# A change to a kernel

A Trainium2 kernel in Tile for eight cores. Each change is traced through the code before it is run; then its result is given, and at the end why.

## The inputs

From the reference program:

~~~python
D_MODEL = 1024
BATCH = 1
SEQ = 1024
DEPTH = 1
CHUNK = 64
D_MIX = D_MODEL
NORM_EPS = 1e-5
GLA_HEADS = 4
GLA_WIDTH = 3 * D_MIX // 8
GLA_DV = GLA_WIDTH // GLA_HEADS
GLA_DK = GLA_DV // 2
GLA_GATE_RANK = 16
GLA_GATE_TEMP = 16.0
RET_HEADS = 4
RET_WIDTH = 3 * D_MIX // 8
RET_DV = RET_WIDTH // RET_HEADS
RET_DK = RET_DV // 2
ROPE_BASE = 10000.0
S5_WIDTH = D_MIX - GLA_WIDTH - RET_WIDTH
S5_GROUP_DIM = 16
S5_GROUPS = S5_WIDTH // S5_GROUP_DIM
S5_STATE = 64
N_EXPERTS = 32
TOP_K = 4
D_FF = D_MODEL
SWIGLU_LIMIT = 7.0
SWIGLU_ALPHA = 1.702
EXPERT_BLOCK = 128
IN_SIZES = (GLA_HEADS * GLA_DK, GLA_HEADS * GLA_DK, GLA_WIDTH, GLA_WIDTH, GLA_GATE_RANK,
            RET_HEADS * RET_DK, RET_HEADS * RET_DK, RET_WIDTH, RET_WIDTH, S5_WIDTH)
IN_COLS = sum(IN_SIZES)
kernel_name = 'hybrid_gla_retnet_s5_moe_adaln'
_first_inputs = setup_float32
_narrow_inputs = setup_float32
~~~

## The kernel

This version passes the check below. Parts that the changes do not touch are left out, as marked.

~~~python
import math
import numpy as np
import concourse.bass as bass
import concourse.tile as tile
from concourse import mybir
from concourse.libnrt import TRN2_NUM_CORES_PER_NODE, PhysicalAddress
from concourse.replica_groups import get_dma_mask_from_physical, logical_to_physical_core_id
F32 = mybir.dt.float32
BF = mybir.dt.bfloat16
I32 = mybir.dt.int32
U32 = mybir.dt.uint32
ALU = mybir.AluOpType
ACTF = mybir.ActivationFunctionType
AX = mybir.AxisListType
GROUPS = [list(range(8))]
DBG = None
CAP = 256
NB = CAP // 128
# ... lines 19 to 32 left out
def _const_tables():
# ... lines 34 to 37 left out
    for r in range(8):
        ang = (r * 128 + t)[:, None] * inv[None, :].astype(np.float32).astype(np.float64)
        c, s = np.cos(ang), np.sin(ang)
# ... lines 41 to 54 left out
        for pr in range(2):
            for hh in range(2):
                w = np.where(n >= 0, np.exp(lg[pr * 2 + hh] * 128.0 * (n + 1)), 0.0)
                core[r, 64 * hh:64 * hh + 64, 784 + pr * 8:792 + pr * 8] = w
# ... lines 59 to 62 left out
    def put(name, arr):
        arr = np.broadcast_to(np.asarray(arr, np.float64), (128, np.asarray(arr).shape[1]))
        cols[name] = (sum(p.shape[1] for p in parts), arr.shape[1])
        parts.append(arr)
# ... lines 67 to 70 left out
    put("ustrict", (k < m).astype(float))
# ... lines 72 to 77 left out
    put("iota", 1 + np.arange(CAP)[None, :].astype(float))
# ... lines 79 to 81 left out
def kernel(tc, ins, outs):
# ... lines 83 to 87 left out
    V, S, G, T = nc.vector, nc.scalar, nc.gpsimd, nc.tensor
# ... lines 89 to 94 left out
    with es:
        big = es.enter_context(tc.sbuf_pool(name="big", bufs=1))
        cp = es.enter_context(tc.sbuf_pool(name="cst", bufs=1))
# ... lines 98 to 102 left out
        def psum(shape, dt=F32):
            state["n"] += 1
            return ps.tile(shape, dt, name=f"ps{state['n']}", tag="ps")
        def bt(name, shape, dt, off):
            return big.tile(shape, dt, name=name, offset=off)
        def warm(n):
            p = psum([128, 512])
            for _ in range(n):
                T.matmul(p[:], identb[:], wide, start=True, stop=True)
# ... lines 112 to 116 left out
            def tile(self, shape, dt, name):
                return mxp.tile(shape, dt, name=name)
        mx = _Mix()
        WM = 106752
        regions = {
            "ang": UP[1], "rot2": UP[1] + 8192, "COS": UP[1] + 16384, "SIN": UP[1] + 20480,
            "TC": UP[1] + 24576, "TS": UP[1] + 28672, "eB": DN[1], "zc": DN[1], "zs": DN[1] + 4096,
            "Bw": DN[1] + 8192,
# ... lines 125 to 135 left out
        def heavy_dma(out_ap, in_ap, after=None):
            i = nc.sync.dma_start(out=out_ap, in_=in_ap)
            sync = mybir.DependencyInfo(mybir.DependencyClass.Sync, mybir.DependencyReason.DATA)
            if len(heavy) >= 2:
                tc.add_manual_dep(i.ins, heavy[-2].ins.name, sync, reason="two weight pieces in flight")
            if after is not None:
                tc.add_manual_dep(i.ins, after.ins.name, sync, reason="the exchange goes first")
            heavy.append(i)
        mod = cp.tile([128, 8, 6], F32, name="mod")
        mod_cc = tc.collective(replica_groups=GROUPS, shared_outs=[mod[:]], sems=1)
        cc = mod_cc.__enter__()
        cst = cp.tile([128, cst_np.shape[1]], F32, name="cst")
        w_in_t = bt("w_in_t", [128, 8, 2576], BF, 65536)
        w_mod_t = bt("w_mod_t", [128, 8, 768], BF, WM)
        w_mod_d = ins["w_mod"][0].rearrange("(k p) c -> p k c", p=128)
# ... lines 151 to 153 left out
        x_t = cp.tile([128, 1024], BF, name="x_t")
        vload(nc.sync, vrA, 0, [("c", ins["c"], 8)])
        nc.scalar.dma_start(out=cst[:, 0:256], in_=cst_dram[:, 0:256])
        nc.sync.dma_start(out=w_mod_t[:, 0:4, :], in_=w_mod_d[:, 0:4, :])
        nc.scalar.dma_start(out=ldt[:], in_=ins["s5_log_dt"][:, :].rearrange("o g -> g o"))
        nc.sync.dma_start(out=areb[:], in_=ins["s5_a_re"][0])
        nc.sync.dma_start(out=aimb[:], in_=ins["s5_a_im"][0])
        nc.sync.dma_start(out=w_mod_t[:, 4:8, :], in_=w_mod_d[:, 4:8, :])
        vload(nc.sync, vrA, 8, [("bmod", ins["b_mod"], 6), ("n1", ins["norm1_w"], 8), ("n2", ins["norm2_w"], 8)])
        nc.sync.dma_start(out=x_t[:], in_=ins["x"][0])
        nc.sync.dma_start(out=cst[:, 256:], in_=cst_dram[:, 256:])
        def C(name):
            o, n = CC[name]
            return cst[:, o:o + n]
        core_t = bt("core_t", [128, 800], F32, 125504)
        nc.gpsimd.dma_start(out=core_t[:], in_=core_dram[bass.ds(pid, 1), :, :].rearrange("o p f -> (o p) f"))
        bx = mx.tile([128, 16, 16], BF, name="bx")
        by = mx.tile([128, 16, 16], BF, name="by")
        bre = ins["s5_b_re"][0].rearrange("g p h -> p g h")
        bim = ins["s5_b_im"][0].rearrange("g p h -> p g h")
        nc.gpsimd.dma_start(out=bx[0:64], in_=bre)
        nc.gpsimd.dma_start(out=bx[64:128], in_=bim)
        nc.gpsimd.dma_start(out=by[0:64], in_=bim)
        nc.gpsimd.dma_start(out=by[64:128], in_=bre)
        a2 = mx.tile([17, 192], BF, name="a2")
        crow = mx.tile([128, 2, 2, 64], BF, name="crow")
        cre = ins["s5_c_re"][0].rearrange("(b g) h p -> (g h) b p", b=2)
        cim = ins["s5_c_im"][0].rearrange("(b g) h p -> (g h) b p", b=2)
# ... lines 182 to 189 stand in the diff
            src = ins["w_up"][0, e].rearrange("(k p) c -> p k c", p=128)
            for q in range(4):
                heavy_dma(wup[e][:, 2 * q:2 * q + 2, :], src[:, 2 * q:2 * q + 2, :], after)
                after = None
        def load_dn(e, off, after=None):
            wdn[e] = bt(f"wdn{e}", [128, 8, 1024], BF, off)
            src = ins["w_down"][0, e].rearrange("(k p) c -> p k c", p=128)
            for q in range(2):
                heavy_dma(wdn[e][:, 4 * q:4 * q + 4, :], src[:, 4 * q:4 * q + 4, :], after)
                after = None
        identb = cp.tile([128, 128], BF, name="identb")
        V.tensor_copy(identb[:], C("ident"))
        identf = C("ident")
        wide = identb[:].unsqueeze(1).to_broadcast([128, 4, 128])
        epst = cp.tile([128, 1], F32, name="epst")
        V.memset(epst[:], EPS)
        def rstd_of(dst, ss, n, width):
            tmp = cp.tile([128, width], F32, name=f"rt{state['n']}", tag=f"rstd{width}")
            state["n"] += 1
            S.activation(tmp[:], ss, ACTF.Ln, bias=epst[:], scale=1.0 / n)
            S.activation(dst, tmp[:], ACTF.Exp, scale=-0.5)
        hpi = cp.tile([128, 1], F32, name="hpi")
# ... lines 212 to 214 left out
        S.activation(dt[:], ldt[:], ACTF.Exp)
        S.preload_act_table_set("silu_and_others")
        vc_ps = psum([128, 8], BF)
        T.transpose(vc_ps[:], vrA[0:8, :], identb[0:8, 0:8])
        vtc = mx.tile([128, 8], F32, name="vtc")
        V.tensor_copy(vtc[:], vc_ps[:])
        cond = mx.tile([128, 8], F32, name="cond")
        S.activation(cond[:], vtc[:], ACTF.Silu)
# ... lines 223 to 228 stand in the diff
            V.tensor_scalar(par[:, 1, hlf, :], aimb[:], dt[:], 1.0 / TWO_PI, ALU.mult, ALU.mult)
            V.tensor_copy(par[:, 2, hlf, :], areb[:])
            V.tensor_copy(par[:, 3, hlf, :], aimb[:])
        par_ps = psum([128, 4, 16])
        for i in range(4):
            T.transpose(par_ps[:, i, :], par[:, i, :, :].rearrange("g c p -> g (c p)"), identf[0:16, 0:16])
# ... lines 235 to 237 left out
        full = [128, 16, 128]
        tp1 = C("tp1")
        tA = bt("tA", full, F32, regions["ang"])
        tI = bt("tI", full, I32, regions["rot2"])
        COS = bt("COS", full, BF, regions["COS"])
        SIN = bt("SIN", full, BF, regions["SIN"])
        eB = bt("eB", full, BF, regions["eB"])
        nv = core_t[:, 768:776]
        msk = core_t[:, 776:784]
        sm = mx.tile([128, 16, 9], F32, name="sm")
        smi = mx.tile([128, 16, 9], I32, name="smi")
        sm2 = mx.tile([128, 16, 9], F32, name="sm2")
        ssin = mx.tile([128, 16, 9], F32, name="ssin")
        scos = mx.tile([128, 16, 9], F32, name="scos")
        sexp = mx.tile([128, 16, 9], F32, name="sexp")
        bsh = [128, 16, 8]
        SC = 1 - 1e-6
        V.tensor_tensor(sm[:, :, 0:8], tau.unsqueeze(2).to_broadcast(bsh), nv.unsqueeze(1).to_broadcast(bsh), ALU.mult)
        V.tensor_copy(sm[:, :, 8], tau)
        V.tensor_copy(smi[:], sm[:])
        V.tensor_tensor(sm[:], sm[:], smi[:], ALU.subtract)
        V.tensor_tensor(sm2[:, :, 0:8], al.unsqueeze(2).to_broadcast(bsh), nv.unsqueeze(1).to_broadcast(bsh), ALU.mult)
        V.tensor_copy(sm2[:, :, 8], al)
        S.activation(ssin[:], sm[:], ACTF.Sin, scale=TWO_PI * SC)
# ... lines 262 to 285 stand in the diff
        V.tensor_scalar(xn[:], x_t[:], rs1[:], None, ALU.mult)
# ... lines 287 to 312 stand in the diff
        def proj(lo, n):
            p = psum([128, n])
            for k in range(8):
                T.matmul(p[:], hT[:, k, :], w_in_t[:, k, lo:lo + n], start=(k == 0), stop=(k == 7))
            return p
        def projT(lo, n):
            p = psum([n, 128])
            for k in range(8):
                T.matmul(p[:], w_in_t[:, k, lo:lo + n], hT[:, k, :], start=(k == 0), stop=(k == 7))
            return p
# ... lines 323 to 337 stand in the diff
        rho = sexp[:, :, 8]
        V.tensor_tensor(wt[:, 0], rho, scos[:, :, 8], ALU.mult)
        V.tensor_tensor(wt[:, 1], rho, ssin[:, :, 8], ALU.mult)
        V.tensor_tensor(wt[:, 2], ar, ar, ALU.mult)
        V.tensor_scalar(wt[:, 0], wt[:, 0], -1.0, None, ALU.add)
# ... lines 343 to 351 left out
        V.tensor_tensor(wt[:, 4], wt[:, 4], wt[:, 8], ALU.subtract)
# ... lines 353 to 361 left out
        for v, (i1, i2) in enumerate([(3, 6), (4, 7)]):
            V.tensor_tensor(bta[v][:], bx[:], wt[:, i1].unsqueeze(2).to_broadcast(b16), ALU.mult)
            G.tensor_tensor(btb[v][:], by[:], wt[:, i2].unsqueeze(2).to_broadcast(b16), ALU.mult)
            V.tensor_tensor(bb[:, v], bta[v][:], btb[v][:], ALU.add)
        bT_ps = psum([128, 4, 128], BF)
        for v in range(2):
            for hf in range(2):
                T.transpose(bT_ps[:, v * 2 + hf, :], bb[:, v, 8 * hf:8 * hf + 8, :].rearrange("p g h -> p (g h)"), identb[:])
        Bw = bt("Bw", [128, 2, 2, 2, 128], BF, regions["Bw"])
        glm = C("glmask")
        for v in range(2):
# ... lines 373 to 395 stand in the diff
        at = mx.tile([8, 128], F32, name="at")
# ... lines 397 to 406 stand in the diff
        def quad(t, j):
            return t[:].rearrange("p (b j e) t -> p b j e t", b=2, j=4)[:, :, j]
        def s5_mm(j):
            b1 = psum([128, 2, 2, 128])
            b2 = psum([128, 2, 2, 128])
            rr = slice(32 * j, 32 * j + 32)
            for v, b in ((0, b1), (1, b2)):
                for hf in range(2):
                    for e in range(2):
                        T.matmul(b[:, hf, e, :], Bw[rr, v, hf, e, :], uT[rr, hf, :], start=True, stop=True, tile_position=(32 * j, 0))
            return b1, b2
        def s5_rot(j, b):
            V.tensor_tensor(quad(rot, j), b[0][:], quad(COS, j), ALU.mult)
            V.tensor_tensor(quad(rot2, j), b[1][:], quad(SIN, j), ALU.mult)
            G.tensor_tensor(quad(rot, j), quad(rot, j), quad(rot2, j), ALU.add)
# ... lines 422 to 434 stand in the diff
            V.tensor_tensor(rt2[:, :, t, :], rv4[:, :, 1 - t, :], RS[:, :, t, :], ALU.mult)
        G.tensor_tensor(
            QK[:, 2:4, :, 0:48].rearrange("p a h c -> p (a h) c"),
            rt1[:].rearrange("p h t c -> p h (t c)"), rt2[:].rearrange("p h t c -> p h (t c)"), ALU.add)
        V.scalar_tensor_tensor(la[:, :, 0:48], z_ps[:].rearrange(z4, h=4), 0.0, zt[:].rearrange(z4, h=4), ALU.min, ALU.subtract)
# ... lines 440 to 445 stand in the diff
        qk_ps = proj(0, 384)
        c_ps = psum([128, 256])
        T.matmul(c_ps[:], C("tri"), laf, start=True, stop=True)
        e_ps = psum([128, 2, 2])
        for pr in range(2):
            T.matmul(e_ps[:, pr, :], laf[:, 128 * pr:128 * pr + 128], C("ends"), start=True, stop=True)
        E1 = bt("E1", [128, 4, 64], F32, DN[1] + 6144)
        E2 = bt("E2", [128, 4, 64], F32, DN[1] + 7168)
        S.activation(E2[:], c_ps[:].rearrange(z4, h=4), ACTF.Exp, scale=-1.0)
# ... lines 455 to 464 stand in the diff
        s5_scan(0)
        vproj(1, 1552)
        s5_rot(2, bq[2])
        bq.append(s5_mm(3))
        V.scalar_tensor_tensor(QK[:, 0, :, 0:48], qk_ps[:, 0:192].rearrange(z4, h=4), 48 ** -0.5, E1[:, :, 0:48], ALU.mult, ALU.mult)
# ... lines 470 to 472 left out
        QKf = QK[:].rearrange("p a h c -> p (a h c)")
        d_ps = psum([128, 4, 96])
        for pr in range(4):
            for hh in range(2):
                kk = QKf[:, 128 * ki[pr] + 64 * hh:128 * ki[pr] + 64 * hh + 64]
                T.matmul(d_ps[64 * hh:64 * hh + 64, pr, :], kk, v_bf[:, pr * 2 + hh, :], start=True, stop=True)
        s5_rot(3, bq[3])
        pay = mx.tile([128, PAY], F32, name="pay")
        payb = pay[:, 0:192].bitcast(BF)
        for pr in range(2):
            S.activation(payb[:, 96 * pr:96 * pr + 96], d_ps[:, pr, :], ACTF.Copy, scale=emd[:, pr, 1:2])
        S.activation(payb[:, 192:384], d_ps[:, 2:4, :].rearrange("p a c -> p (a c)"), ACTF.Copy)
        G.tensor_tensor(pay[:, 192:194], emd[:, :, 0], emd[:, :, 1], ALU.mult)
        qkT_ps = psum([128, 8, 128], BF)
        for i in range(8):
            T.transpose(qkT_ps[:, i, :], QKf[:, 128 * i:128 * i + 128], identb[:])
        qkT = mx.tile([128, 8, 128], BF, name="qkT")
        S.activation(qkT[:], qkT_ps[:], ACTF.Copy)
# ... lines 491 to 495 left out
        g_ps = [proj(lo, 384) for lo in (768, 1936)]
        sc_ps = []
        for hh in range(2):
            p = psum([128, 4, 128])
            rr = slice(64 * hh, 64 * hh + 64)
            for pr in range(4):
                T.matmul(p[:, pr, :], qkT[rr, ki[pr], :], qkT[rr, qi[pr], :], start=True, stop=True)
            sc_ps.append(p)
        xe_ps = psum([128, 16])
# ... lines 505 to 510 stand in the diff
        G.tensor_scalar(cneg[:, 1, :, 0, :], crow[:, :, 1, :], -1.0, None, ALU.mult)
        G.tensor_scalar(cneg[:, 1, :, 1, :], crow[:, :, 0, :], -1.0, None, ALU.mult)
        G.memset(Cw[:], 0.0)
        PQ = mx.tile([128, 2, 16, 8], F32, name="PQ")
        G.tensor_tensor(sm2[:, :, 0:8], sexp[:, :, 0:8], msk.unsqueeze(1).to_broadcast(bsh), ALU.mult)
# ... lines 516 to 527 stand in the diff
        nc.sync.dma_start(out=g1b[:], in_=gd[16:24, :].rearrange("a b -> (a b)").partition_broadcast(128))
        w_out_t = bt("w_out_t", [128, 8, 1024], BF, DN[0])
# ... lines 530 to 540 stand in the diff
        for g in range(16):
            S.activation(eB[:, g, :], tp1, ACTF.Exp, scale=al[:, g:g + 1])
        S.preload_act_table_set("silu_and_others")
        zc = bt("zc", full, BF, regions["ang"])
        zs = bt("zs", full, BF, regions["ang"] + 4096)
        V.tensor_tensor(zc[:], zsc[:], COS[:], ALU.mult)
        V.tensor_tensor(zs[:], zsc[:], SIN[:], ALU.mult)
        gs = bt("gs", [128, 768], F32, regions["Bw"] + 2048)
# ... lines 549 to 551 left out
        PT = bt("PT", [128, 2, 4, 128], BF, regions["Bw"] + 5120)
        causal = C("causal")
        for hh in range(2):
            V.scalar_tensor_tensor(PT[:, hh], sc_ps[hh][:], 3.0e38, causal.unsqueeze(1).to_broadcast([128, 4, 128]), ALU.min, ALU.mult)
        vtB_ps = psum([128, NVB], BF)
        T.transpose(vtB_ps[:], vrB[:], identb[0:NVB, 0:NVB])
        cT_ps = psum([128, 4, 128], BF)
        for v in range(2):
            for hf in range(2):
                T.transpose(cT_ps[:, v * 2 + hf, :], cneg[:, v, hf].rearrange("p c q -> p (c q)"), identb[:])
        vt = cp.tile([128, NVB], F32, name="vt")
        S.activation(vt[:], vtB_ps[:], ACTF.Copy)
        vt1 = cp.tile([128, NVB], F32, name="vt1")
        S.activation(vt1[:], vtB_ps[:], ACTF.Identity, bias=1.0)
# ... lines 566 to 572 left out
        TCt = bt("TCt", full, BF, regions["TC"])
        TSt = bt("TSt", full, BF, regions["TS"])
        V.tensor_tensor(TCt[:], eB[:], COS[:], ALU.mult)
        V.tensor_tensor(TSt[:], eB[:], SIN[:], ALU.mult)
        y_ps = [psum([128, 128]) for hf in range(2)]
        o_ps = [psum([128, 4, 96]) for hh in range(2)]
        def y_mm(hf, carry):
            for g4 in range(4):
                seq = []
                for e in range(2):
                    g = hf * 8 + g4 * 2 + e
                    if carry:
                        seq += [(Cx[:, 0, g, :], TCt[:, g, :]), (Cx[:, 1, g, :], TSt[:, g, :])]
                    else:
                        seq += [(Cw[:, 0, g, :], zc[:, g, :]), (Cw[:, 1, g, :], zs[:, g, :])]
                for i, (l, r) in enumerate(seq):
                    T.matmul(y_ps[hf][32 * g4:32 * g4 + 32, :], l, r, start=(i == 0 and not carry), stop=(i == 3 and carry), tile_position=(0, 32 * g4))
        for hf in range(2):
            y_mm(hf, False)
# ... lines 592 to 617 stand in the diff
            for s in range(7):
                T.matmul(rs_ps[:, pr, :], dgr[:, pr, s, :], pallb[:, s, 192 + 96 * pr:288 + 96 * pr], start=(s == 0), stop=(s == 6))
        xp_ps = psum([128, 16])
        T.matmul(xp_ps[:], identf, uvr[:, 0], start=True, stop=False)
# ... lines 622 to 628 stand in the diff
        G.tensor_tensor(Cx[:, 1], Cw[:, 1], xp[:].unsqueeze(2).to_broadcast([128, 16, 32]), ALU.mult)
        dgg = bt("dgg", [128, 2, 7, 128], BF, regions["eB"])
        for pr in range(2):
            for s in range(7):
                V.tensor_scalar(dgg[:, pr, s, :], identb[:], W[:, s, pr:pr + 1], None, ALU.mult)
        yT = mx.tile([128, 2, 128], F32, name="yT")
        yb = mx.tile([128, 2, 128], BF, name="yb")
        for hf in range(2):
            y_mm(hf, True)
            V.scalar_tensor_tensor(yT[:, hf, :], uT[:, hf, :], VC("d", 2)[:, hf:hf + 1], y_ps[hf][:], ALU.mult, ALU.add)
            S.activation(yT[:, hf, :], yT[:, hf, :], ACTF.Gelu_apprx_tanh)
        S.preload_act_table_set("natural_log_exp_and_others")
        G.tensor_tensor(gs[:], gs[:], nw[:], ALU.mult)
        gst_ps = psum([128, 2, 96])
        for pr in range(2):
            for s in range(7):
                T.matmul(gst_ps[:, pr, :], dgg[:, pr, s, :], pallb[:, s, 96 * pr:96 * pr + 96], start=(s == 0), stop=(s == 6))
        A2b = bt("A2b", [128, 1024], F32, regions["COS"])
        sh2r = bt("sh2r", [128, 1024], F32, regions["SIN"])
        nc.sync.dma_start(out=A2b[:], in_=ad[:].rearrange("a b -> (a b)").partition_broadcast(128))
        nc.sync.dma_start(out=sh2r[:], in_=gd[24:32, :].rearrange("a b -> (a b)").partition_broadcast(128))
        load_dn(order[0], DN[2])
        def zero(t, after=None):
            heavy_dma(part[t % 2][512 * (t // 2):512 * (t // 2) + 512, :].rearrange("(p a r) f -> p a (r f)", p=128, a=2), zt2[:].unsqueeze(1).to_broadcast([128, 2, 1024]), after)
# ... lines 653 to 671 stand in the diff
            rr = slice(64 * hh, 64 * hh + 64)
            for pr in range(4):
                T.matmul(o_ps[hh][:, pr, :], qkT[rr, qi[pr], :], Sb[rr, pr, :], start=False, stop=(pr == 3))
        zg_ps = [psum([128, 128]) for hf in range(2)]
        for hf in range(2):
            for k in range(2):
                T.matmul(zg_ps[hf][:], wglu[:, k, 128 * hf:128 * hf + 128], yb[:, k, :], start=(k == 0), stop=(k == 1))
# ... lines 679 to 711 stand in the diff
            T.transpose(mT_ps[:, k, :], mixed[:, 128 * k:128 * k + 128], identb[:])
# ... lines 713 to 719 stand in the diff
        row_cc = tc.collective(replica_groups=GROUPS, shared_outs=[xall[:], gall[:]], sems=2)
        cc = row_cc.__enter__()
        x1 = cp.tile([128, 1024], F32, name="x1")
        op = []
        for hf in range(2):
            sl = slice(512 * hf, 512 * hf + 512)
# ... lines 726 to 728 left out
            op.append(p)
# ... lines 730 to 738 left out
        for hf in range(2):
            p = psum([128, 4, 128])
            for k in range(4):
                T.transpose(p[:, k, :], x1[:, (4 * hf + k) * 128:(4 * hf + k + 1) * 128], identf)
            xps.append(p)
# ... lines 744 to 746 left out
        for hf in range(2):
            S.activation(sq2[:, 512 * hf:512 * hf + 512], x1[:, 512 * hf:512 * hf + 512], ACTF.Square, accum_out=ss2h[:, hf:hf + 1])
# ... lines 749 to 751 left out
        rstd_of(rs2[:], ss2[:], 1024.0, 1)
        S.activation(x1T[:, 4:8, :], xps[1][:], ACTF.Copy)
        x1n = bt("x1n", [128, 1024], BF, regions["rot2"])
        h2f = bt("h2f", [128, 1024], F32, regions["TS"])
# ... lines 756 to 760 left out
        for k in range(8):
            T.matmul(lg_ps[:], x1T[:, k, :], rwa[:, k, :], start=(k == 0), stop=(k == 7))
        lg = mo.tile([128, 32], F32, name="lg")
        V.scalar_tensor_tensor(lg[:], lg_ps[:], rs2[:], rconst[:], ALU.mult, ALU.add)
# ... lines 765 to 773 left out
        S.activation(ge[:], mv[:, 0:4], ACTF.Exp, bias=nm[:], accum_out=gsum[:])
        mif = mo.tile([128, 8], F32, name="mif")
        V.tensor_copy(mif[:], mi[:])
        iof = C("iota")[:, 0:32]
        V.tensor_scalar(mif[:], mif[:], 1.0, None, ALU.add)
        sel = mo.tile([128, 4, 32], F32, name="sel")
        V.tensor_tensor(sel[:], iof.unsqueeze(1).to_broadcast([128, 4, 32]), mif[:, 0:4].unsqueeze(2).to_broadcast([128, 4, 32]), ALU.is_equal)
# ... lines 781 to 783 left out
        V.tensor_tensor(sel[:], sel[:], ge[:].unsqueeze(2).to_broadcast([128, 4, 32]), ALU.mult)
        gd32 = mo.tile([128, 32], F32, name="gd32")
        V.tensor_reduce(gd32[:], sel[:].rearrange("p q e -> p e q"), AX.X, ALU.add)
# ... lines 787 to 793 left out
        G.tensor_copy(vals[:, :, :, 1].rearrange("p t j -> p (t j)"), C("p").to_broadcast([128, 32]))
# ... lines 795 to 801 left out
        T.matmul(pos_ps[:], ustb[:], Mb[:], start=True, stop=False)
        for t in range(8):
            T.matmul(pos_ps[:, t + 1:9, :], onesb[:], Mb[:, t:t + 1, :].to_broadcast([128, 8 - t, 4]), start=False, stop=(t == 7))
        pos = mo.tile([128, 8, 4], F32, name="pos")
        placed = V.scalar_tensor_tensor(pos[:], pos_ps[:, 0:8, :], 1.0, Mb[:, 0:8, :], ALU.add, ALU.mult)
        def tables():
            V.tensor_copy(vals[:, :, :, 2], gm[:])
            V.tensor_tensor(vals[:, :, :, 3], gm[:], vals[:, :, :, 2], ALU.subtract)
            V.tensor_scalar(cnt_i[:], pos_ps[:, 8, :], 1.0, float(CAP), ALU.max, ALU.min)
        cnt_i = mo.tile([128, 4], I32, name="cnt_i")
        zero(0, placed)
# ... lines 813 to 815 left out
        for q in range(2):
            gls.append([bt(f"{nm}{q}", [128, CAP], F32, DN[3] + o + 1024 * q) for nm, o in (("g", 0), ("l", 2048), ("s", 12288))])
        yTt = bt("yTt", [128, 8, CAP], BF, DN[3] + 8192)
# ... lines 819 to 823 left out
        def regs(eng):
            for e in range(4):
                n = eng.value_load(cnt_i[0:1, e:e + 1], min_val=1, max_val=CAP)
# ... lines 827 to 836 left out
        G.tensor_tensor(bg2[:], VC("bdn", 32).rearrange("p (e c) -> p e c", e=4), g2c.unsqueeze(1).to_broadcast([128, 4, 8]), ALU.mult)
# ... lines 838 to 841 left out
        def find(e):
            oh = bt(f"oh{e}", [128, 8, CAP], BF, DN[3] + 4096)
            for t in range(8):
                eng = G if e == order[0] and t > 5 else V
                eng.tensor_scalar(oh[:, t, :], iotab[:], pos[:, t, e:e + 1], None, ALU.is_equal)
            if e == order[0]:
# ... lines 848 to 862 left out
            for b in range(NB):
                t = wk.tile([128, 1024], BF, name=f"xg{e}_{b}", tag="xg", bufs=4)
                gathers.append(nc.gpsimd.indirect_dma_start(out=t[:], out_offset=None, in_=xall[:], in_offset=bass.IndirectOffsetOnAxis(gi[:, b:b + 1], 0)))
                xg.append(t)
# ... lines 867 to 871 left out
            for b in range(NB):
                sl = slice(b, b + 1)
                V.tensor_scalar(iv[:, b, 0:1], C("p"), float(1024 + 128 * b), None, ALU.add)
# ... lines 875 to 877 left out
        def fetch(e, xg):
            XT = wk.tile([128, 8, CAP], BF, name=f"XT{e}", tag="XT")
            for b in range(NB):
                p = psum([128, 8, 128], BF)
                for k in range(8):
                    T.transpose(p[:, k, :], xg[b][:, 128 * k:128 * k + 128], identb[:])
                if b == 0:
                    V.tensor_copy(XT[:, :, 0:128], p[:])
                else:
                    S.activation(XT[:, 0:4, 128:256], p[:, 0:4, :], ACTF.Copy)
                    V.tensor_copy(XT[:, 4:8, 128:256], p[:, 4:8, :])
            return XT
        def up(e, XT, de, hooks):
            act = wk.tile([128, 8, CAP], BF, name=f"act{e}", tag="act")
# ... lines 892 to 894 left out
            for f in range(8):
# ... lines 896 to 898 left out
                for c in (f, f + 8):
                    p = psum([128, CAP])
                    for k in range(8):
                        T.matmul(dyn(p[:], T, de), wup[e][:, k, 128 * c:128 * c + 128], dyn(XT[:, k, :], T, de), start=(k == 0), stop=(k == 7))
                    pp.append(p)
                bcol = vo["bup"] + 16 * e
                g, l, s = gls[f % 2]
                S.activation(dyn(g[:], S, de), dyn(pp[0][:], S, de), ACTF.Relu, scale=-1.0, bias=bneg[:, 8 * e + f:8 * e + f + 1])
                S.activation(dyn(s[:], S, de), dyn(g[:], S, de), ACTF.Silu, scale=-ALPHA, bias=a7[:])
# ... lines 908 to 912 left out
        def down(e, act, de, mid=None):
            for q in range(2):
                pp = [psum([128, CAP]) for _ in range(4)]
# ... lines 916 to 921 left out
                for c in range(4 * q, 4 * q + 4):
                    p = pp[c % 4]
                    if c % 2:
                        S.activation(dyn(yTt[:, c, :], S, de), dyn(p[:], S, de), ACTF.Identity, bias=bg2[:, e, c:c + 1], scale=g2s[:, c:c + 1])
# ... lines 926 to 929 left out
        def deliver(e, q):
            gate, si = jobs[e][0:2]
            mine = []
            for b in range(NB):
                p = psum([128, 4, 128], BF)
                for c in range(4):
                    T.transpose(p[:, c, :], yTt[:, 4 * q + c, 128 * b:128 * b + 128], identb[:])
# ... lines 937 to 940 left out
                else:
                    S.activation(yb2[:], pf, ACTF.Copy, scale=gate[:, b:b + 1])
                sc = nc.gpsimd.indirect_dma_start(out=part[q][:], out_offset=bass.IndirectOffsetOnAxis(si[:, b:b + 1], 0), in_=yb2[:], in_offset=None, compute_op=ALU.add)
                for o in mine:
                    tc.declare_no_dep(sc.ins, o.ins, reason="other rows")
                if b == 0:
                    for o in scat[q]:
                        tc.add_manual_dep(sc.ins, o.ins.name, sync, reason="same rows")
                mine.append(sc)
            scat[q] = mine
        jobs = {}
        for _ in find(order[0]):
# ... lines 953 to 956 left out
        for _ in find(order[1]):
# ... lines 958 to 961 left out
        load_dn(order[1], DN[1])
        load_up(order[2], UP[1])
        load_dn(order[2], DN[0])
        S.preload_act_table_set("silu_and_others")
        XT = fetch(order[0], jobs[order[0]][2])
# ... lines 967 to 992 left out
        for h in range(2):
            for o in scat[h]:
                tc.add_manual_dep(cc.triggers[h].ins, o.ins.name, sync, reason="the partial rows")
# ... lines 996 to 1035 left out
~~~

## The check

Each version is built for the chip and then run in the instruction-level simulator with its race detector on. The run must end, and the outputs must be finite and agree with the reference within bounds. A version can fail by a data race, a semaphore race, a deadlock, NaN or inf, wrong values, a read of memory that it has not written, or a refusal by the build. The simulator fills memory that was never written with NaN and refuses most reads of bytes that still belong to an earlier tile. Tile gives a tile its slot at its first write; tiles of one tag take their slots in the order in which the code first writes them, while other ready work may be reordered; a deadlock over slots is found when the kernel is built.

## Change 1, to the kernel above

~~~diff
--- before.py
+++ after.py
@@ -182,8 +182,15 @@
         rwb = cp.tile([128, 8, 32], BF, name="rwb")
         rbb = cp.tile([128, 32], BF, name="rbb")
         w_in_d = ins["w_in"][0].rearrange("(k p) c -> p k c", p=128)
-        for lo, hi in [(2320, 2576), (1152, 1552), (0, 384), (384, 768), (1552, 1936), (768, 1152), (1936, 2320)]:
-            heavy_dma(w_in_t[:, :, lo:hi], w_in_d[:, :, lo:hi])
+        def load_in(lo, hi, after=None):
+            heavy_dma(w_in_t[:, :, lo:hi], w_in_d[:, :, lo:hi], after)
+        load_in(2320, 2576)
+        nc.sync.dma_start(out=a2[0:16, :], in_=ins["gla_w_a2"][0])
+        nc.sync.dma_start(out=a2[16:17, :], in_=ins["gla_b_a"][:, :])
+        nc.sync.dma_start(out=crow[:, :, 0, :], in_=cre)
+        nc.sync.dma_start(out=crow[:, :, 1, :], in_=cim)
+        nc.sync.dma_start(out=rwb[:], in_=ins["router_w"][0].rearrange("(k p) e -> p k e", p=128))
+        nc.sync.dma_start(out=rbb[:], in_=ins["router_b"][0].partition_broadcast(128))
         wup, wdn = {}, {}
         def load_up(e, off, after=None):
             wup[e] = bt(f"wup{e}", [128, 8, 2048], BF, off)
@@ -223,6 +230,12 @@
         chl = mx.tile([128, 8, 2], BF, name="chl")
         V.tensor_copy(chl[:, :, 0], cond[:])
         V.tensor_tensor(chl[:, :, 1], cond[:], chl[:, :, 0], ALU.subtract)
+        mod_ps = psum([128, 6, 4])
+        def mod_mm(half):
+            for j in range(6):
+                for k in range(4):
+                    T.matmul(mod_ps[:, j, 2 * half:2 * half + 2], w_mod_t[:, 4 * half + k, j * 128:(j + 1) * 128], chl[:, 4 * half + k, :], start=(k == 0), stop=(k == 3))
+        mod_mm(0)
         par = mx.tile([16, 4, 2, 64], F32, name="par")
         for hlf in range(2):
             V.tensor_scalar(par[:, 0, hlf, :], areb[:], dt[:], None, ALU.mult)
@@ -262,24 +275,26 @@
         S.activation(scos[:], sm[:], ACTF.Abs)
         S.activation(scos[:], scos[:], ACTF.Sin, scale=-TWO_PI * SC, bias=hpi[:])
         S.preload_act_table_set("natural_log_exp_and_others")
+        S.activation(sexp[:], sm2[:], ACTF.Exp)
         sq = bt("sq", [128, 1024], BF, 119040)
         ss1 = mx.tile([128, 1], F32, name="ss1")
         S.activation(sq[:], x_t[:], ACTF.Square, accum_out=ss1[:])
         rs1 = mx.tile([128, 1], F32, name="rs1")
         rstd_of(rs1[:], ss1[:], 1024.0, 1)
-        S.activation(sexp[:], sm2[:], ACTF.Exp)
         S.preload_act_table_set("silu_and_others")
         vtA_ps = psum([128, NA], BF)
         T.transpose(vtA_ps[:], vrA[:], identb[0:NA, 0:NA])
         vtA = mx.tile([128, NA], F32, name="vtA")
         V.tensor_copy(vtA[:], vtA_ps[:])
-        mod_ps = psum([128, 6, 2])
-        for j in range(6):
-            for k in range(8):
-                T.matmul(mod_ps[:, j, :], w_mod_t[:, k, j * 128:(j + 1) * 128], chl[:, k, :], start=(k == 0), stop=(k == 7))
+        mod_mm(1)
+        gaT = mx.tile([17, 128], F32, name="gaT")
+        a2f = mx.tile([17, 192], F32, name="a2f")
         mod_mine = mx.tile([128, 6], F32, name="mod_mine")
-        V.tensor_tensor(mod_mine[:], mod_ps[:, :, 0], vtA[:, 8:14], ALU.add)
-        V.tensor_tensor(mod_mine[:], mod_ps[:, :, 1], mod_mine[:], ALU.add)
+        V.tensor_reduce(mod_mine[:], mod_ps[:], AX.X, ALU.add)
+        placed = V.tensor_tensor(mod_mine[:], mod_mine[:], vtA[:, 8:14], ALU.add)
+        load_in(1152, 1552, placed)
+        for lo, hi in [(0, 384), (384, 768), (1552, 1936), (768, 1152), (1936, 2320)]:
+            load_in(lo, hi)
         V.tensor_tensor(tA[:], tau.unsqueeze(2).to_broadcast(full), tp1.unsqueeze(1).to_broadcast(full), ALU.mult)
         V.tensor_copy(tI[:], tA[:])
         xn = bt("xn", [128, 1024], BF, 119040 + 2048)
@@ -287,26 +302,32 @@
         xT_ps = psum([128, 8, 128], BF)
         for k in range(8):
             T.transpose(xT_ps[:, k, :], xn[:, k * 128:(k + 1) * 128], identb[:])
-        V.tensor_tensor(tA[:], tA[:], tI[:], ALU.subtract)
+        V.tensor_tensor(tA[:, 0:8], tA[:, 0:8], tI[:, 0:8], ALU.subtract)
         inc = cc.remote_dma_broadcast_einops(mod[:], mod_mine[:], remote_sem=cc.sems[0], repeat="R p f -> S p R f")
         cc.wait_inc(cc.sems[0], inc, acquire=[mod[:]])
         mod_cc.__exit__(None, None, None)
+        G.memset(gaT[:], 1.0)
+        G.tensor_copy(a2f[:], a2[:])
+        G.tensor_tensor(tA[:, 8:16], tA[:, 8:16], tI[:, 8:16], ALU.subtract)
+        la = mx.tile([128, 4, 64], F32, name="la")
+        QK = mx.tile([128, 4, 4, 64], BF, name="QK")
+        G.memset(la[:], 0.0)
+        G.memset(QK[:], 0.0)
+        dgr = bt("dgr", [128, 2, 7, 128], BF, WM)
+        def dgr_of(pr):
+            G.tensor_tensor(
+                dgr[:, pr], identb[:].unsqueeze(1).to_broadcast([128, 7, 128]),
+                core_t[:, 784 + 8 * pr:791 + 8 * pr].unsqueeze(2).to_broadcast([128, 7, 128]), ALU.mult)
+        dgr_of(0)
         modf = mod[:].rearrange("p r f -> p (r f)")
         sh1, sc1, g1c, sh2, sc2, g2c = [modf[:, 8 * i:8 * i + 8] for i in range(6)]
-        nc.gpsimd.dma_start(out=a2[0:16, :], in_=ins["gla_w_a2"][0])
-        nc.gpsimd.dma_start(out=a2[16:17, :], in_=ins["gla_b_a"][:, :])
-        nc.gpsimd.dma_start(out=crow[:, :, 0, :], in_=cre)
-        nc.gpsimd.dma_start(out=crow[:, :, 1, :], in_=cim)
-        nc.gpsimd.dma_start(out=rwb[:], in_=ins["router_w"][0].rearrange("(k p) e -> p k e", p=128))
-        nc.gpsimd.dma_start(out=rbb[:], in_=ins["router_b"][0].partition_broadcast(128))
         A1 = mx.tile([128, 8], F32, name="A1")
         V.scalar_tensor_tensor(A1[:], sc1, 1.0, vtA[:, 14:22], ALU.add, ALU.mult)
+        A2 = cp.tile([128, 8], F32, name="A2")
+        V.scalar_tensor_tensor(A2[:], sc2, 1.0, vtA[:, 22:30], ALU.add, ALU.mult)
         hT = bt("hT", [128, 8, 128], BF, 119040 + 4096)
         for k in range(8):
-            if k % 2:
-                S.activation(hT[:, k, :], xT_ps[:, k, :], ACTF.Identity, bias=sh1[:, k:k + 1], scale=A1[:, k:k + 1])
-            else:
-                V.tensor_scalar(hT[:, k, :], xT_ps[:, k, :], A1[:, k:k + 1], sh1[:, k:k + 1], ALU.mult, ALU.add)
+            V.tensor_scalar(hT[:, k, :], xT_ps[:, k, :], A1[:, k:k + 1], sh1[:, k:k + 1], ALU.mult, ALU.add)
         dbg("hT", hT[:])
         dbg("mod", mod[:])
         S.activation(SIN[:], tA[:], ACTF.Sin, scale=TWO_PI * SC)
@@ -323,15 +344,11 @@
         uT = mx.tile([128, 2, 128], BF, name="uT")
         u_ps = [projT(2320 + 128 * hf, 128) for hf in range(2)]
         ga_ps = projT(1152, 16)
+        cosw = bt("cosw", full, F32, regions["rot2"])
+        S.activation(cosw[:], tA[:], ACTF.Abs)
         for hf in range(2):
             S.activation(uT[:, hf, :], u_ps[hf][:], ACTF.Copy)
-        gaT = mx.tile([17, 128], F32, name="gaT")
-        a2f = mx.tile([17, 192], F32, name="a2f")
-        G.memset(gaT[:], 1.0)
-        G.tensor_copy(a2f[:], a2[:])
         S.activation(gaT[0:16, :], ga_ps[:], ACTF.Copy)
-        cosw = bt("cosw", full, F32, regions["rot2"])
-        S.activation(cosw[:], tA[:], ACTF.Abs)
         S.activation(COS[:], cosw[:], ACTF.Sin, scale=-TWO_PI * SC, bias=hpi[:])
         S.preload_act_table_set("natural_log_exp_and_others")
         wt = mx.tile([128, 10, 16], F32, name="wt")
@@ -373,23 +390,10 @@
             V.tensor_tensor(
                 Bw[:, v], bT_ps[:, 2 * v:2 * v + 2, :].unsqueeze(2).to_broadcast([128, 2, 2, 128]),
                 glm.unsqueeze(1).unsqueeze(3).to_broadcast([128, 2, 2, 128]), ALU.mult)
-        z_ps = psum([128, 192])
-        T.matmul(z_ps[:], gaT[:], a2f[:], start=True, stop=True)
-        r_ps = proj(1168, 384)
-        zt = mx.tile([128, 192], F32, name="zt")
-        S.activation(zt[:], z_ps[:], ACTF.Abs)
-        S.activation(zt[:], zt[:], ACTF.Exp, scale=-1.0)
-        S.activation(zt[:], zt[:], ACTF.Ln, bias=1.0)
-        la = mx.tile([128, 4, 64], F32, name="la")
-        QK = mx.tile([128, 4, 4, 64], BF, name="QK")
         Cw = mx.tile([128, 2, 16, 32], BF, name="Cw")
         part = [dram.tile([1024 + CAP, 512], BF, name=f"part{h}") for h in range(2)]
         zt2 = bt("zt2", [128, 1024], BF, 129024)
-        G.memset(la[:], 0.0)
-        G.memset(QK[:], 0.0)
         z4 = "p (h c) -> p h c"
-        A2 = cp.tile([128, 8], F32, name="A2")
-        V.scalar_tensor_tensor(A2[:], sc2, 1.0, vtA[:, 22:30], ALU.add, ALU.mult)
         gt_ps = psum([48, 128])
         at_ps = psum([8, 128])
         gt = mx.tile([48, 128], F32, name="gt")
@@ -397,10 +401,6 @@
         gd = dram.tile([48, 128], F32, name="gd")
         ad = dram.tile([8, 128], F32, name="ad")
         g1b = bt("g1b", [128, 1024], F32, 121408)
-        T.transpose(gt_ps[:], modf, identf)
-        T.transpose(at_ps[:], A2[:], identf)
-        S.activation(gt[:], gt_ps[:], ACTF.Copy)
-        S.activation(at[:], at_ps[:], ACTF.Copy)
         rot = bt("rot", full, F32, regions["ang"])
         rot2 = bt("rot2", full, F32, regions["rot2"])
         zsc = bt("zsc", full, BF, regions["TS"])
@@ -422,13 +422,34 @@
         def s5_scan(j):
             for g in (2 * j, 2 * j + 1, 8 + 2 * j, 9 + 2 * j):
                 V.tensor_tensor_scan(zsc[:, g, :], rho[:, g:g + 1].to_broadcast([128, 128]), rot[:, g, :], 0.0, ALU.mult, ALU.add)
+        dgr_of(1)
+        rconst = cp.tile([128, 32], F32, name="rconst")
+        rwf = mx.tile([128, 8, 32], F32, name="rwf")
+        rwa = cp.tile([128, 8, 32], F32, name="rwa")
+        G.tensor_copy(rwf[:], rwb[:])
+        G.tensor_tensor(rwa[:], rwf[:], A2[:].unsqueeze(2).to_broadcast([128, 8, 32]), ALU.mult)
+        sh2b = bt("sh2b", [128, 8, 128], F32, WM + 3584)
+        G.tensor_copy(sh2b[:], sh2.unsqueeze(2).to_broadcast([128, 8, 128]))
+        iotab = cp.tile([128, CAP], BF, name="iotab")
+        G.tensor_copy(iotab[:], C("iota"))
+        ustb = cp.tile([128, 128], BF, name="ustb")
+        G.tensor_copy(ustb[:], C("ustrict"))
+        onesb = cp.tile([128, 128], BF, name="onesb")
+        G.memset(onesb[:], 1.0)
         rt1 = bt("rt1", [128, 8, 2, 24], F32, 119040)
         rt2 = bt("rt2", [128, 8, 2, 24], F32, 121088)
+        bq = [s5_mm(0)]
+        z_ps = psum([128, 192])
+        T.matmul(z_ps[:], gaT[:], a2f[:], start=True, stop=True)
+        r_ps = proj(1168, 384)
+        bq.append(s5_mm(1))
+        zt = mx.tile([128, 192], F32, name="zt")
+        S.activation(zt[:], z_ps[:], ACTF.Abs)
+        S.activation(zt[:], zt[:], ACTF.Exp, scale=-1.0)
+        S.activation(zt[:], zt[:], ACTF.Ln, bias=1.0)
         rv4 = r_ps[:].rearrange("p (h t c) -> p h t c", h=8, t=2)
         RC = core_t[:, 0:384].rearrange("p (h t c) -> p h t c", h=8, t=2)
         RS = core_t[:, 384:768].rearrange("p (h t c) -> p h t c", h=8, t=2)
-        bq = [s5_mm(0)]
-        bq.append(s5_mm(1))
         s5_rot(0, bq[0])
         V.tensor_tensor(rt1[:], rv4, RC, ALU.mult)
         for t in range(2):
@@ -440,6 +461,10 @@
         laf = la[:].rearrange("p h c -> p (h c)")
         PAY = 192 + 2 + 16
         pall = bt("pall", [128, 8, PAY], F32, 114688)
+        T.transpose(gt_ps[:], modf, identf)
+        T.transpose(at_ps[:], A2[:], identf)
+        S.activation(gt[:], gt_ps[:], ACTF.Copy)
+        S.activation(at[:], at_ps[:], ACTF.Copy)
         pay_cc = tc.collective(replica_groups=GROUPS, shared_outs=[pall[:]], sems=1)
         cc = pay_cc.__enter__()
         s5_rot(1, bq[1])
@@ -455,10 +480,18 @@
         S.activation(E1[:], c_ps[:].rearrange(z4, h=4), ACTF.Exp)
         emd = mx.tile([128, 2, 2], F32, name="emd")
         S.activation(emd[:], e_ps[:], ACTF.Exp)
+        vj = mx.tile([128, 96], BF, name="vj")
+        vmu = mx.tile([128, 4], F32, name="vmu")
         v_bf = mx.tile([128, 8, 96], BF, name="v_bf")
         def vproj(i, lo):
             v_ps = proj(lo, 384)
-            S.activation(v_bf[:, 4 * i:4 * i + 4, :].rearrange("p h c -> p (h c)"), v_ps[:], ACTF.Copy)
+            if i == 0:
+                S.activation(v_bf[:, 0:4, :].rearrange("p h c -> p (h c)"), v_ps[:], ACTF.Copy)
+            else:
+                for h in range(4):
+                    S.activation(vj[:], v_ps[:, 96 * h:96 * h + 96], ACTF.Copy, scale=-1.0 / 96.0, accum_out=vmu[:, h:h + 1])
+                for h in range(4):
+                    S.activation(v_bf[:, 4 + h, :], v_ps[:, 96 * h:96 * h + 96], ACTF.Identity, bias=vmu[:, h:h + 1])
         vproj(0, 384)
         bq.append(s5_mm(2))
         V.tensor_tensor(QK[:, 1, :, 0:48], qk_ps[:, 192:384].rearrange(z4, h=4), E2[:, :, 0:48], ALU.mult)
@@ -505,6 +538,10 @@
         T.matmul(xe_ps[:], identf, ze2[:, 0], start=True, stop=False)
         T.matmul(xe_ps[:], C("jmat"), ze2[:, 1], start=False, stop=True)
         V.tensor_copy(pay[:, 194:210], xe_ps[:])
+        rc_ps = psum([128, 32])
+        for k in range(8):
+            T.matmul(rc_ps[:], sh2b[:, k, :], rwf[:, k, :], start=(k == 0), stop=(k == 7))
+        V.tensor_tensor(rconst[:], rc_ps[:], rbb[:], ALU.add)
         cneg = bt("cneg", [128, 2, 2, 2, 64], BF, DN[1] + 6144)
         G.tensor_copy(cneg[:, 0, :, 0, :], crow[:, :, 0, :])
         G.tensor_scalar(cneg[:, 0, :, 1, :], crow[:, :, 1, :], -1.0, None, ALU.mult)
@@ -516,12 +553,21 @@
         G.tensor_tensor(PQ[:, 0], sm2[:, :, 0:8], scos[:, :, 0:8], ALU.mult)
         G.tensor_tensor(PQ[:, 1], sm2[:, :, 0:8], ssin[:, :, 0:8], ALU.mult)
         om = mx.tile([128, 8], F32, name="om")
+        Wx = mx.tile([128, 12, 2], F32, name="Wx")
+        Wy = mx.tile([128, 12, 2], F32, name="Wy")
+        G.memset(Wx[:], 1.0)
+        G.memset(Wy[:], 1.0)
         G.tensor_scalar(om[:], msk, -1.0, 1.0, ALU.mult, ALU.add)
         inc = cc.remote_dma_broadcast_einops(pall[:], pay[:], remote_sem=cc.sems[0], repeat="R p f -> S p R f")
         cc.wait_inc(cc.sems[0], inc, acquire=[pall[:]])
         pay_cc.__exit__(None, None, None)
+        order = [2, 0, 1, 3]
         vload(nc.sync, vrB, 0, [("d", ins["s5_d"], 2), ("bglu", ins["s5_b_glu"], 2), ("bup", ins["b_up"], 64), ("bdn", ins["b_down"], 32)])
-        order = [2, 0, 1, 3]
+        wglu = bt("wglu", [128, 2, 256], BF, regions["Bw"] + 7168)
+        nc.sync.dma_start(out=wglu[:], in_=ins["s5_w_glu"][0].rearrange("(k p) c -> p k c", p=128))
+        nw = mx.tile([128, 768], BF, name="nw")
+        nc.sync.dma_start(out=nw[:, 0:384], in_=ins["gla_norm_w"][0].partition_broadcast(128))
+        nc.sync.dma_start(out=nw[:, 384:768], in_=ins["ret_norm_w"][0].partition_broadcast(128))
         load_up(order[0], UP[0])
         nc.sync.dma_start(out=gd[:], in_=gt[:])
         nc.sync.dma_start(out=ad[:], in_=at[:])
@@ -530,11 +576,6 @@
         w_out_d = ins["w_out"][0].rearrange("(k p) c -> p k c", p=128)
         for q in range(2):
             heavy_dma(w_out_t[:, 4 * q:4 * q + 4, :], w_out_d[:, 4 * q:4 * q + 4, :])
-        wglu = bt("wglu", [128, 2, 256], BF, regions["Bw"] + 7168)
-        nc.sync.dma_start(out=wglu[:], in_=ins["s5_w_glu"][0].rearrange("(k p) c -> p k c", p=128))
-        nw = mx.tile([128, 768], BF, name="nw")
-        nc.sync.dma_start(out=nw[:, 0:384], in_=ins["gla_norm_w"][0].partition_broadcast(128))
-        nc.sync.dma_start(out=nw[:, 384:768], in_=ins["ret_norm_w"][0].partition_broadcast(128))
         load_up(order[1], UP[2])
         G.memset(zt2[:], 0.0)
         fnw = cp.tile([128, 1024], BF, name="fnw")
@@ -592,26 +633,20 @@
         for hh in range(2):
             for pr in range(4):
                 T.matmul(o_ps[hh][:, pr, :], PT[:, hh, pr, :], v_bf[:, 2 * pr + hh, :], start=(pr == 0), stop=False)
-        dgr = bt("dgr", [128, 2, 8, 128], BF, regions["rot2"])
-        for pr in range(2):
-            V.tensor_tensor(
-                dgr[:, pr], identb[:].unsqueeze(1).to_broadcast([128, 8, 128]),
-                core_t[:, 784 + 8 * pr:792 + 8 * pr].unsqueeze(2).to_broadcast([128, 8, 128]), ALU.mult)
         pallb = pall[:].bitcast(BF)
-        W = mx.tile([128, 8, 2], F32, name="W")
-        Aq = mx.tile([128, 8, 2], F32, name="Aq")
         mskb = msk.unsqueeze(2).to_broadcast([128, 8, 2])
-        G.tensor_tensor(Aq[:], pall[:, :, 192:194], mskb, ALU.mult)
-        G.tensor_tensor(Aq[:], Aq[:], om[:].unsqueeze(2).to_broadcast([128, 8, 2]), ALU.add)
-        G.tensor_copy(W[:, 6, :], Aq[:, 7, :])
-        for s in range(5, -1, -1):
-            G.tensor_tensor(W[:, s, :], W[:, s + 1, :], Aq[:, s + 1, :], ALU.mult)
-        G.tensor_tensor(W[:, 0:7, :], W[:, 0:7, :], mskb[:, 0:7, :], ALU.mult)
+        G.tensor_tensor(Wx[:, 0:7], pall[:, 1:8, 192:194], mskb[:, 1:8], ALU.mult)
+        G.tensor_tensor(Wx[:, 0:7], Wx[:, 0:7], om[:, 1:8].unsqueeze(2).to_broadcast([128, 7, 2]), ALU.add)
+        G.tensor_tensor(Wy[:, 0:7], Wx[:, 0:7], Wx[:, 1:8], ALU.mult)
+        G.tensor_tensor(Wx[:, 0:7], Wy[:, 0:7], Wy[:, 2:9], ALU.mult)
+        G.tensor_tensor(Wy[:, 0:7], Wx[:, 0:7], Wx[:, 4:11], ALU.mult)
+        W = mx.tile([128, 7, 2], F32, name="W")
+        G.tensor_tensor(W[:], Wy[:, 0:7], mskb[:, 0:7], ALU.mult)
         UV = mx.tile([128, 2, 16, 8], F32, name="UV")
         xs = pall[:, :, 194:210].rearrange("p s g -> p g s")
         V.tensor_tensor(UV[:, 0], xs, PQ[:, 0], ALU.mult)
         V.tensor_tensor(UV[:, 1], xs, PQ[:, 1], ALU.mult)
-        uvr = mx.tile([128, 2, 16], F32, name="uvr")
+        uvr = bt("uvr", [128, 2, 16], F32, 128704)
         V.tensor_reduce(uvr[:], UV[:], AX.X, ALU.add)
         rs_ps = psum([128, 2, 96])
         for pr in range(2):
@@ -622,7 +657,7 @@
         T.matmul(xp_ps[:], C("jmat"), uvr[:, 1], start=False, stop=True)
         Sb = mx.tile([128, 4, 96], BF, name="Sb")
         S.activation(Sb[:, 2:4, :], rs_ps[:], ACTF.Copy)
-        xp = mx.tile([128, 16], F32, name="xp")
+        xp = bt("xp", [128, 16], F32, 128832)
         V.tensor_copy(xp[:], xp_ps[:])
         Cx = bt("Cx", [128, 2, 16, 32], BF, regions["zs"])
         V.tensor_tensor(Cx[:, 0], Cw[:, 0], xp[:].unsqueeze(2).to_broadcast([128, 16, 32]), ALU.mult)
@@ -653,19 +688,6 @@
         for pr in range(2):
             V.tensor_scalar(Sb[:, pr, :], gst_ps[:, pr, :], emd[:, pr, 0:1], None, ALU.mult)
         V.tensor_copy(yb[:], yT[:])
-        rconst = cp.tile([128, 32], F32, name="rconst")
-        rwf = mx.tile([128, 8, 32], F32, name="rwf")
-        rwa = cp.tile([128, 8, 32], F32, name="rwa")
-        G.tensor_copy(rwf[:], rwb[:])
-        G.tensor_tensor(rwa[:], rwf[:], A2[:].unsqueeze(2).to_broadcast([128, 8, 32]), ALU.mult)
-        sh2b = bt("sh2b", [128, 8, 128], F32, regions["TC"])
-        G.tensor_copy(sh2b[:], sh2.unsqueeze(2).to_broadcast([128, 8, 128]))
-        iotab = cp.tile([128, CAP], BF, name="iotab")
-        G.tensor_copy(iotab[:], C("iota"))
-        ustb = cp.tile([128, 128], BF, name="ustb")
-        G.tensor_copy(ustb[:], C("ustrict"))
-        onesb = cp.tile([128, 128], BF, name="onesb")
-        G.memset(onesb[:], 1.0)
         mixT = bt("mixT", [128, 8, 128], BF, regions["rot2"] + 4096)
         sg = mx.tile([128, 2, 128], F32, name="sg")
         for hh in range(2):
@@ -679,33 +701,23 @@
         for hf in range(2):
             V.tensor_scalar(sg[:, hf, :], zg_ps[hf][:], VC("bglu", 2)[:, hf:hf + 1], -43.0, ALU.add, ALU.max)
         mixed = bt("mixed", [128, 768], BF, regions["rot2"] + 6144)
-        oc = bt("oc", [128, 2, 4, 96], F32, regions["ang"])
+        og = bt("og", [128, 2, 4, 96], F32, regions["ang"])
         osq = bt("osq", [128, 2, 4, 96], F32, regions["ang"] + 4096)
-        mu = mx.tile([128, 2, 2], F32, name="mu")
         ms = mx.tile([128, 2, 4], F32, name="ms")
-        for hh in range(2):
-            S.activation(oc[:, hh, 0:2, :], o_ps[hh][:, 0:2, :], ACTF.Copy)
-            V.tensor_reduce(mu[:, hh], o_ps[hh][:, 2:4, :], AX.X, ALU.add)
-            V.tensor_scalar(mu[:, hh], mu[:, hh], -1.0 / 96.0, None, ALU.mult)
-            V.tensor_tensor(oc[:, hh, 2:4, :], o_ps[hh][:, 2:4, :], mu[:, hh].unsqueeze(2).to_broadcast([128, 2, 96]), ALU.add)
-        for hh in range(2):
-            S.activation(osq[:, hh], oc[:, hh], ACTF.Square)
-            V.tensor_reduce(ms[:, hh], osq[:, hh], AX.X, ALU.add)
-        rsd = mx.tile([128, 8], F32, name="rsd")
-        rstd_of(rsd[:], ms[:].rearrange("p a b -> p (a b)"), 96.0, 8)
-        for hf in range(2):
-            S.activation(sg[:, hf, :], sg[:, hf, :], ACTF.Exp, scale=-1.0)
-            S.activation(sg[:, hf, :], sg[:, hf, :], ACTF.Ln, bias=1.0)
-            S.activation(sg[:, hf, :], sg[:, hf, :], ACTF.Exp, scale=-1.0)
-        oc8 = oc[:].rearrange("p a b c -> p (a b) c")
         mx8 = mixed[:].rearrange("p (b a c) -> p a b c", a=2, c=96)
         gs8 = gs[:].rearrange("p (b a c) -> p a b c", a=2, c=96)
         for hh in range(2):
-            for b in range(4):
-                V.scalar_tensor_tensor(mx8[:, hh, b], oc[:, hh, b], rsd[:, 4 * hh + b:4 * hh + b + 1], gs8[:, hh, b], ALU.mult, ALU.mult)
-        rc_ps = psum([128, 32])
-        for k in range(8):
-            T.matmul(rc_ps[:], sh2b[:, k, :], rwf[:, k, :], start=(k == 0), stop=(k == 7))
+            S.activation(osq[:, hh], o_ps[hh][:], ACTF.Square)
+        for hh in range(2):
+            V.tensor_tensor(og[:, hh], o_ps[hh][:], gs8[:, hh], ALU.mult)
+            V.tensor_reduce(ms[:, hh], osq[:, hh], AX.X, ALU.add)
+        S.activation(sg[:], sg[:], ACTF.Exp, scale=-1.0)
+        rsd = mx.tile([128, 2, 4], F32, name="rsd")
+        rstd_of(rsd[:].rearrange("p a b -> p (a b)"), ms[:].rearrange("p a b -> p (a b)"), 96.0, 8)
+        S.activation(sg[:], sg[:], ACTF.Ln, bias=1.0)
+        S.activation(sg[:], sg[:], ACTF.Exp, scale=-1.0)
+        for hh in range(2):
+            V.tensor_tensor(mx8[:, hh], og[:, hh], rsd[:, hh].unsqueeze(2).to_broadcast([128, 4, 96]), ALU.mult)
         warm(6)
         mT_ps = psum([128, 6, 128], BF)
         for k in range(6):
@@ -713,7 +725,6 @@
         V.tensor_copy(mixT[:, 0:3, :], mT_ps[:, 0:3, :])
         S.activation(mixT[:, 3:6, :], mT_ps[:, 3:6, :], ACTF.Copy)
         V.tensor_tensor(mixT[:, 6:8, :], yT[:], sg[:], ALU.mult)
-        V.tensor_tensor(rconst[:], rc_ps[:], rbb[:], ALU.add)
         dbg("mixT", mixT[:])
         xall = dram.tile([1024, 1024], BF, name="xall")
         gall = bt("gall", [128, 8, 32], F32, UP[1] + 7168)
~~~

### Trace

1. Hunks, in order.
- h1: `load_in`; only columns 2320–2576 load at once. a2, crow, rwb and rbb move from the Pool queue to `nc.sync`.
- h2: `mod_ps` becomes [128,6,4], filled by `mod_mm(0)` and `mod_mm(1)`.
- h3: sexp moves up; mod_mine is a reduce plus an add; the other w_in pieces follow `placed`.
- h4: tA subtract split V/G; memsets and A2 move up; new `dgr` at WM; hT all on V.
- h5–h7: cosw, the z/r projections and gt/at transposes move.
- h8: `dgr_of(1)`, router preparation, `sh2b` at WM+3584.
- h9–h10: transposes; retention v centred with vj and vmu.
- h11–h13: rc_ps early; Wx, Wy; wglu and nw loads earlier.
- h14–h15: W by doubling; uvr and xp at 128704 and 128832.
- h16–h18: old preparation removed; normalisation rewritten with og, osq, rsd.

2. h1 operands. A cast during DMA is a GpSimd feature only, by the Trainium skill's DMA page, so a float32 source would be refused on sync. a2, crow, rwb and rbb are BF. Other BF tiles already load on sync without a cast: `x_t`, `w_in_t`, and `nw` from `gla_norm_w`. The dtypes of these six inputs are not printed; the visible inputs are all bf16 at the boundary. Nothing printed makes them differ.

3. Does the sync queue block itself? `load_in(1152, 1552, placed)` waits for a V add. That add needs w_mod_t (both halves), vrA, cst and cond, all issued on sync or scalar before it. When it issues, `heavy` has one entry, so `heavy[-2]` is not used; for (0,384) it names the 2320 piece. Nothing upstream of `placed` reads a later sync DMA: x_t also precedes it. No cycle.

4. mod_ps. For half 0, j=0: columns 0:2, k=0..3 with `start=(k == 0)`. Half 1 writes columns 2:4. Could the `start` of half 1 spoil half 0? The PSUM page says that first_mm clears bits, not data, and each 4-matmul group closes before the next begins. Half 0 is finished, so its data stays. Columns written per j are 0,1,2,3: all 24, so the X reduce reads no unwritten element. The sum is hi+lo over k=0..7, the old value. mod_mine [128,6] matches.

5. tA. V writes 0:8 and G writes 8:16, disjoint; SIN reads all after both. tA is F32 and tI I32 on G. The GpSimd page says that its ordinary elementwise path computes in fp32, and neither operand is in PSUM. cosw reuses tI's bytes (rot2) and is written after both subtracts in code.

6. WM bytes. w_in_t ends at 65536+8·2576·2=106752. dgr takes 2·7·128·2=3584, to 110336; sh2b takes 4096, to 114432; pall starts at 114688. w_mod_t (106752–119040) is the earlier tile; its last reader, `mod_mm(1)`, precedes the exchange and dgr's first write. Does a later tile land on dgr before the `rs_ps` matmuls? wup and wdn offsets are left out. yTt at DN[3]+8192 and s at DN[3]+12288 end at DN[3]+14336; with zt2 at 129024 this fits DN[3]=114688, which suggests 98304–114688 as a weight slot, but which one is not shown. `load_dn(order[0], DN[2])` comes after rs_ps; w_out_t at DN[0] comes before. This stays an unseen residue.

7. dgr contents. Seven columns `784 + 8 * pr:791 + 8 * pr`; the readers use `for s in range(7)`. Every element read is written, by `dgr_of(0)` and `dgr_of(1)`.

8. uvr 128704–128832, xp 128832–128896. core_t is 125504+3200=128704, and zt2 starts at 129024. Both fit the gap. Later s tiles come after in code, behind xp's readers.

9. gaT: `G.memset` over 17 rows, then S writes rows 0:16; row 16 keeps 1. a2f copies a2, loaded by sync. la and QK memsets precede the writes to 0:48, in code order on tracked tiles.

10. PSUM tag order after Bw (slot count left out; eight banks at most). First writes: bq0 two, z, r, bq1 two, gt, at: eight. qk_ps needs a bank: `s5_rot(0, bq[0])` is earlier in code and frees two once rot and rot2 are done. c_ps and e_ps follow, with z freed by la and r by rt1 and rt2, all earlier in V's order; gt and at are freed by S copies written before. v_ps takes such banks; bq2 takes two more after s5_rot(1). No release depends on a later first write. At rc_ps the live ones are two g_ps, two sc_ps, xe_ps and itself: six, plus anything in the omitted lines. xe is freed by `pay[:, 194:210]`, and rc by the rconst add.

11. rc_ps reads sh2b and rwf, both written by G earlier; rbb is from sync. One PSUM operand per V instruction.

12. Centring. For i=1, each h: vj = −v/96 and `accum_out=vmu[:, h:h + 1]` holds −mean. The accumulator adds fp32 results, by the activation-tables page, so vj's BF form does not matter; sq already pairs a BF output with an F32 accumulator. Then v+vmu goes to heads 4..7. o_ps uses `v_bf[:, 2 * pr + hh, :]`: pr=2,3 give heads 4..7, and d_ps uses the same ones. Output is linear in v over tokens, so the mean over 96 columns becomes zero up to bf16 rounding. The old explicit mu is replaced validly, including the carried state through pallb.

13. W by hand. Wx[i]=Aq[i+1] for i=0..6, Wx[7..11]=1. Wy[i]=Wx[i]Wx[i+1]; Wx[i]=Wy[i]Wy[i+2]; Wy[i]=Wx[i]Wx[i+4]. For i=0: Aq[1..7] and a 1. i=3: Aq[4..7]. i=6: Aq[7]. Old: W[6]=Aq[7], W[s]=W[s+1]Aq[s+1]. Equal. Indices reach 10 of 12, and the memsets of 1.0 fill the rest first.

14. Normalisation. og at ang is 3072 bytes; osq at +4096 ends at 7168, within 8192. zc and zs there were read by `y_mm(hf, False)` beforehand. S Square and V multiply both read o_ps banks; same-bank accesses of two engines would collide, but Tile serialises a same-bank pair. mx8[:, hh] is [128,4,96], matching rsd broadcast and gs8. `sg` is now handled over both halves; the Exp, Ln, Exp chain is unchanged.

15. Space: mx adds vj, vmu, Wx, Wy (about 416 bytes) and drops Aq, uvr, xp, mu (about 288). cp only moves. Growth is small. wglu moved up: Bw+7168 ends at Bw+8192, beyond PT's end at Bw+7168.

16. Weighing. No fault follows from a printed line. The riskiest new access is dgr in w_mod_t's bytes, closed in front by the order of `mod_mm(1)` and `dgr_of(0)`, and behind by the rs_ps reads preceding `load_dn(order[0], DN[2])`, with DN[0] unseen. The int32 operand on G and the sync loads are smaller doubts. The forecast is a pass.

Verdict before the run: it passes the check (chance of passing: 79 in 100).

### Result

The version passed the check.

## Why change 1 passed

A near version deadlocked:

~~~text
concourse.bass_interp.DeadlockException: Deadlock detected!
Tile pall_476 (needed by I-481, InstRemoteDMABroadcastHostgenTriggerAnt from kernel.py::469) is waiting for a slot of tag 'offset=114688 bytes=6720 bufs=1 align_bytes=32' of pool 'big' (bufs=1); live tiles on the bytes of that tag's free slots: sh2b_423.
Tile A2b_893 (needed by I-895, InstDMACopy from kernel.py::683) is waiting for a slot of tag 'offset=49152 bytes=4096 bufs=1 align_bytes=32' of pool 'big' (bufs=1); all of that tag's slots are held by COS_223.
If the tiles on a line above must be live at the same time, raise bufs= for their tag or give some of them another tag.
[cut]
~~~

From that version to this one:

~~~diff
--- before.py
+++ after.py
@@ -314,9 +314,9 @@
         G.memset(la[:], 0.0)
         G.memset(QK[:], 0.0)
-        dgr = bt("dgr", [128, 2, 8, 128], BF, WM)
+        dgr = bt("dgr", [128, 2, 7, 128], BF, WM)
         def dgr_of(pr):
             G.tensor_tensor(
-                dgr[:, pr], identb[:].unsqueeze(1).to_broadcast([128, 8, 128]),
-                core_t[:, 784 + 8 * pr:792 + 8 * pr].unsqueeze(2).to_broadcast([128, 8, 128]), ALU.mult)
+                dgr[:, pr], identb[:].unsqueeze(1).to_broadcast([128, 7, 128]),
+                core_t[:, 784 + 8 * pr:791 + 8 * pr].unsqueeze(2).to_broadcast([128, 7, 128]), ALU.mult)
         dgr_of(0)
         modf = mod[:].rearrange("p r f -> p (r f)")
@@ -429,5 +429,5 @@
         G.tensor_copy(rwf[:], rwb[:])
         G.tensor_tensor(rwa[:], rwf[:], A2[:].unsqueeze(2).to_broadcast([128, 8, 32]), ALU.mult)
-        sh2b = bt("sh2b", [128, 8, 128], F32, WM + 4096)
+        sh2b = bt("sh2b", [128, 8, 128], F32, WM + 3584)
         G.tensor_copy(sh2b[:], sh2.unsqueeze(2).to_broadcast([128, 8, 128]))
         iotab = cp.tile([128, CAP], BF, name="iotab")
@@ -647,5 +647,5 @@
         V.tensor_tensor(UV[:, 0], xs, PQ[:, 0], ALU.mult)
         V.tensor_tensor(UV[:, 1], xs, PQ[:, 1], ALU.mult)
-        uvr = bt("uvr", [128, 2, 16], F32, 119040)
+        uvr = bt("uvr", [128, 2, 16], F32, 128704)
         V.tensor_reduce(uvr[:], UV[:], AX.X, ALU.add)
         rs_ps = psum([128, 2, 96])
@@ -658,5 +658,5 @@
         Sb = mx.tile([128, 4, 96], BF, name="Sb")
         S.activation(Sb[:, 2:4, :], rs_ps[:], ACTF.Copy)
-        xp = bt("xp", [128, 16], F32, 119168)
+        xp = bt("xp", [128, 16], F32, 128832)
         V.tensor_copy(xp[:], xp_ps[:])
         Cx = bt("Cx", [128, 2, 16, 32], BF, regions["zs"])
~~~

The riskiest place is the strip from `WM` to `pall`. `dgr` takes 2·7·128·2 = 3584 bytes from 106752. `sh2b` then takes 110336–114432, which ends 256 bytes below `pall` at 114688.

In the near version `dgr` took 4096 bytes, so `sh2b` covered 110848–114944 and overlapped `pall` by 256 bytes. The message says `pall_476` waits while `sh2b_423` is live. The instruction that needs `pall` is I-481, at the line that counts to `cc = pay_cc.__enter__()`. The readers of `sh2b`, the `rc_ps` matmuls, stand later in the code. The deciding rule, that a tile claims its bytes at its first write and needs the older tile released, comes from the message and Tile's slot rule. The leg from I-481 back to `rc_ps` is not named; likely the matmuls depend on work queued behind it.

`pall` ends at 121408, so the old `uvr` (119040) and `xp` (119168) lay inside it. In the code `uvr` is first written before the `rs_ps` matmuls and `xp` before the `gst_ps` matmuls, and both groups of matmuls read `pallb`: likely a second cycle, not run on its own. Now 128704–128896 sits between `core_t` and `zt2`. The A2b line is likely downstream.

On a chip. No chip run of this version is shown, and a pass in the simulator leaves that open.

The trace in hindsight. The deciding step is 6: it adds `dgr` and `sh2b` to 114432 and sets that against `pall` at 114688. It does not ask when `pall` is claimed, which `pay_cc.__enter__()` does before `rc_ps` reads `sh2b`. Step 8 places `uvr` and `xp` in a free gap, without noting that `pall` runs to 121408.



Step 2 guesses the input dtypes, step 6 guesses `DN[3]` and the weight slots, and step 10 leaves the slot count and omitted lines open. The pass settles, for the simulator, the sync loads, the int32 operand on Pool, the slot order and the later reuse of the strip.

To carry over. When tiles are moved to hand-set offsets, add each end in bytes against the next tile's start. Check overlaps against where that tile is first claimed, which for a collective's shared output that nothing wrote before, like `pall` here, is its `__enter__()`, and where the older tile is last read or written.
